# A change to a kernel

A Trainium2 kernel in raw Bass for eight cores. Each change is traced through the code before it is run; then its result is given, and at the end why.

## The inputs

From the reference program:

~~~python
D_MODEL = 1024
BATCH = 16
SEQ = 2048
DEPTH = 4
N_MIXERS = 3
D_FF = 4 * D_MODEL
N_GROUPS = 4
GROUP_DIM = D_MODEL // N_GROUPS
POOL_WINDOWS = (2, 4, 8, 16)
CONV_WIDTH = 31
CONV_PAD = CONV_WIDTH // 2
D_CONV = D_MODEL
NORM_EPS = 1e-6
LN_EPS = 1e-5
RES_SCALE = (2 * DEPTH) ** -0.5
kernel_name = 'hybrid_pool_conv_fourier_encoder'
def setup_inputs(seed: int = 0) -> dict:
    key = jax.random.key(seed)
    keys = iter(jax.random.split(key, 64))
    f32 = jnp.float32
    def dense(shape, fan_in, scale=1.0):
        return jax.random.normal(next(keys), shape, f32) * (scale * fan_in ** -0.5)
    def gain(n):
        return 1.0 + 0.02 * jax.random.normal(next(keys), (n,), f32)
    def bias(n):
        return 0.02 * jax.random.normal(next(keys), (n,), f32)
    inp = {'x': jax.random.normal(next(keys), (BATCH, SEQ, D_MODEL), f32)}
    def mlp_params(i):
        inp[f'l{i}_norm_mlp'] = gain(D_MODEL)
        inp[f'l{i}_mlp_up'] = dense((D_MODEL, D_FF), D_MODEL)
        inp[f'l{i}_mlp_down'] = dense((D_FF, D_MODEL), D_FF, RES_SCALE)
    def pool_params(i):
        inp[f'l{i}_norm_mix'] = gain(D_MODEL)
        inp[f'l{i}_pool_w_in'] = dense((D_MODEL, D_MODEL), D_MODEL)
        inp[f'l{i}_pool_w_group'] = dense((N_GROUPS, GROUP_DIM, GROUP_DIM), GROUP_DIM)
        inp[f'l{i}_pool_scale'] = gain(D_MODEL)
        inp[f'l{i}_pool_w_out'] = dense((D_MODEL, D_MODEL), D_MODEL, RES_SCALE)
        mlp_params(i)
    def conv_params(i):
        inp[f'l{i}_norm_mix'] = gain(D_MODEL)
        inp[f'l{i}_conv_w_in'] = dense((D_MODEL, 2 * D_CONV), D_MODEL)
        inp[f'l{i}_conv_dw'] = dense((CONV_WIDTH, D_CONV), CONV_WIDTH)
        inp[f'l{i}_conv_dw_bias'] = bias(D_CONV)
        inp[f'l{i}_conv_ln_g'] = gain(D_CONV)
        inp[f'l{i}_conv_ln_b'] = bias(D_CONV)
        inp[f'l{i}_conv_w_out'] = dense((D_CONV, D_MODEL), D_CONV, RES_SCALE)
        mlp_params(i)
    def fourier_params(i):
        inp[f'l{i}_norm_mix'] = gain(D_MODEL)
        inp[f'l{i}_fourier_w_in'] = dense((D_MODEL, D_MODEL), D_MODEL)
        inp[f'l{i}_fourier_w_out'] = dense((D_MODEL, D_MODEL), D_MODEL, RES_SCALE)
        mlp_params(i)
    pool_params(0)
    conv_params(1)
    fourier_params(2)
    pool_params(3)
    inp['final_norm'] = gain(D_MODEL)
    return inp
~~~

## The kernel

This version passes the check below. Parts that the changes do not touch are left out, as marked.

~~~python
import math
import numpy as np
import ml_dtypes
import concourse.bass as bass
import concourse.mybir as mybir
from concourse.bass_utils import run_bass_kernel_spmd
F32 = mybir.dt.float32
BF16 = mybir.dt.bfloat16
AF = mybir.ActivationFunctionType
ALU = mybir.AluOpType
POOL_WINDOWS = (2, 4, 8, 16)
CONV_W = 31
CONV_PAD = 15
NORM_EPS = 1e-6
LN_EPS = 1e-5
TT = 512
GRAN = 256
class Cfg:
    def __init__(self, S=2048, D=1024, FF=4096, NSEQ=2, kinds=("pool", "conv", "four", "pool"),
                 layer_ids=None, final=True, SL=512, arena_bytes=220160, dma_scratch=8192):
        self.S, self.D, self.FF, self.NSEQ = S, D, FF, NSEQ
        self.kinds = tuple(kinds)
        self.layer_ids = tuple(layer_ids) if layer_ids is not None else tuple(range(len(kinds)))
        self.final = final
        self.DC = D // 128
        self.GC = self.DC // 4
        self.DG = D // 4
        self.NT = S // TT
        self.TC = S // 128
        self.SL = SL
        self.arena_bytes = arena_bytes
        self.dma_scratch = dma_scratch
        assert D % 512 == 0 and S % TT == 0 and FF % SL == 0 and self.TC % 2 == 0
def vec_layout(cfg):
    lay, off = {}, 0
    def put(name, n):
        nonlocal off
        lay[name] = off
        off += n
    DC = cfg.DC
    for kind, li in zip(cfg.kinds, cfg.layer_ids):
# ... lines 42 to 54 left out
    for kind, li in zip(cfg.kinds, cfg.layer_ids):
# ... lines 56 to 66 left out
def pack_vecs(cfg, inputs):
    lay, nv = vec_layout(cfg)
    DC = cfg.DC
    V = np.zeros((128, nv), np.float32)
    def colmajor(v):
        return np.asarray(v, np.float32).reshape(DC, 128).T
    for name, off in lay.items():
# ... lines 74 to 89 left out
def const_tables(cfg):
# ... lines 91 to 96 left out
    DG, GC, S, TC, NT = cfg.DG, cfg.GC, cfg.S, cfg.TC, cfg.NT
# ... lines 98 to 111 left out
    def trig(f, tt_, kk):
        return f(2.0 * np.pi * ((np.outer(tt_, kk) % S).astype(np.float64)) / S)
# ... lines 114 to 118 left out
    so = trig(np.sin, np.concatenate([t[512:513], t[1:512]]), k1)
    def chunks(x):
        return x.reshape(x.shape[0] // 128, 128, x.shape[1]).transpose(1, 0, 2).reshape(128, -1)
# ... lines 122 to 126 left out
class Prog:
    ENG = ("pe", "act", "dve", "pool", "sp")
    def __init__(self):
        self.ops = {e: [] for e in self.ENG}
        self.lastw = {}
        self.readers = {}
        self.chan_ops = {}
        self.gcache = {}
        self.seq = 0
# ... lines 136 to 145 left out
        off = ap.offset % pstep if pstep > 0 else ap.offset
# ... lines 147 to 163 left out
    def add(self, eng, build, reads=(), writes=(), chan=None, group=None):
        op = Op()
        op.eng, op.build, op.chan, op.group, op.signal = eng, build, chan, group, False
# ... lines 167 to 169 left out
        def dep(d):
            if d is None:
                return
            if d.chan is None and d.eng == "pe" and eng == "pe" and chan is None:
                return
            if chan is not None and d.chan == chan and d.group == group:
                return
            key = ("c", d.chan) if d.chan else ("e", d.eng)
            cur = deps.get(key)
            if cur is None or d.seq > cur.seq:
                deps[key] = d
# ... lines 181 to 238 left out
    def sem_keys(self):
        keys = [("e", e) for e in self.ENG if any(o.chan is None for o in self.ops[e])]
        keys += [("c", ch) for ch in self.chan_ops]
        return keys
    def emit(self, block, sems, final_waits):
        attr = {"pe": "tensor", "act": "scalar", "dve": "vector", "pool": "gpsimd", "sp": "sync"}
        for e in self.ENG:
# ... lines 246 to 248 left out
            def body(eng, ops=ops, e=e):
                for op in ops:
                    for key, val in op.waits:
                        eng.wait_ge(sems[key], val)
                    ins = op.build(eng)
                    if op.chan:
                        ins.then_inc(sems[("c", op.chan)], 16)
                    elif op.signal:
                        ins.then_inc(sems[("e", e)], 1)
                if e == "sp":
                    for key, val in final_waits:
                        eng.wait_ge(sems[key], val)
            getattr(block, attr[e])(body)
def al(x, a=GRAN):
    return (x + a - 1) // a * a
class Rot:
    def __init__(self, items):
        self.items = list(items)
        self.i = 0
    def next(self):
        v = self.items[self.i % len(self.items)]
        self.i += 1
        return v
class Builder:
    def __init__(self, cfg):
        self.cfg = cfg
        self.P = Prog()
        self.nc = bass.Bass("TRN2", target_bir_lowering=False, dynamic_dma_scratch_size=cfg.dma_scratch)
        self.out_final = []
    def mm(self, out, lhsT, rhs, start, stop):
        self.P.add("pe", lambda e: e.matmul(out, lhsT, rhs, start=start, stop=stop),
                   reads=[lhsT, rhs], writes=[out])
    def act(self, out, in_, func, bias=None, scale=None, eng="act"):
        reads = [in_]
        kw = {}
        if bias is not None:
            kw["bias"] = bias
            if not isinstance(bias, (int, float)):
                reads.append(bias)
        if scale is not None:
            kw["scale"] = scale
            if not isinstance(scale, (int, float)):
                reads.append(scale)
        self.P.add(eng, lambda e: e.activation(out, in_, func, **kw), reads=reads, writes=[out])
    def tt(self, out, in0, in1, op, eng="dve"):
        self.P.add(eng, lambda e: e.tensor_tensor(out, in0, in1, op), reads=[in0, in1], writes=[out])
    def ts(self, out, in0, s1, op0, s2=None, op1=None, eng="dve"):
        reads = [in0] + [s for s in (s1, s2) if s is not None and not isinstance(s, (int, float))]
        if op1 is None:
            self.P.add(eng, lambda e: e.tensor_scalar(out, in0, s1, None, op0), reads=reads, writes=[out])
        else:
            self.P.add(eng, lambda e: e.tensor_scalar(out, in0, s1, s2, op0, op1), reads=reads, writes=[out])
    def scan(self, out, in0, in1, init=0.0):
        self.P.add("dve", lambda e: e.tensor_tensor_scan(out, in0, in1, init, ALU.add, ALU.subtract),
                   reads=[in0, in1] + ([] if isinstance(init, float) else [init]), writes=[out])
    def stt(self, out, in0, scalar, in1, op0, op1, eng="dve"):
        reads = [in0, in1] + ([] if isinstance(scalar, (int, float)) else [scalar])
        self.P.add(eng, lambda e: e.scalar_tensor_tensor(out, in0, scalar, in1, op0, op1),
                   reads=reads, writes=[out])
    def copy(self, out, in_, eng="dve"):
        if eng == "act":
            self.act(out, in_, AF.Copy)
        else:
            self.P.add(eng, lambda e: e.tensor_copy(out, in_), reads=[in_], writes=[out])
    def recip(self, out, in_):
        self.P.add("dve", lambda e: e.reciprocal(out, in_), reads=[in_], writes=[out])
    def memset(self, ap, val, eng="dve"):
        self.P.add(eng, lambda e: e.memset(ap, val), writes=[ap])
    def dma(self, q, chan, group, out, in_, **kw):
        return self.P.add(q, lambda e: e.dma_start(out=out, in_=in_, **kw), reads=[in_], writes=[out],
                          chan=chan, group=group)
    def view(self, off, dtype, dims):
        esz = 2 if dtype == BF16 else 4
        n = 1
        for d in dims:
            n *= d
        nb = n * esz
        assert off % 4 == 0 and nb % 4 == 0, (off, nb)
        assert off + nb <= self.cfg.arena_bytes, ("arena overflow", off, nb, self.cfg.arena_bytes)
        ap = self.arena[:, off // 4:(off + nb) // 4]
        if dtype != F32:
            ap = ap.bitcast(dtype)
        if len(dims) == 2:
            ap = ap.rearrange("p (a b) -> p a b", a=dims[0])
        elif len(dims) == 3:
            ap = ap.rearrange("p (a b c) -> p a b c", a=dims[0], b=dims[1])
        return ap
    def slab_plan(self):
        cfg = self.cfg
        D, DC, FF, SL, S = cfg.D, cfg.DC, cfg.FF, cfg.SL, cfg.S
        W = self.wdram
# ... lines 340 to 342 left out
        def rows(ap):
            return ap.rearrange("(kc p) n -> p kc n", p=128)
# ... lines 345 to 376 left out
    def w_issue(self):
        while self.w_issued < len(self.plan) and self.w_free[self.plan[self.w_issued][1]]:
            key, slot, pieces = self.plan[self.w_issued]
            self.w_free[slot] = False
            views = []
            for (off, dims, src) in pieces:
                dst = self.view(self.W_SLOTS[slot] + off, F32 if key[2] == "x" else BF16, dims)
                views.append(dst)
                self.dma("pool", f"w{slot}", key, dst, src)
            self.w_map[key] = (slot, views)
            self.w_issued += 1
    def w_get(self, *key):
        self.w_issue()
        return self.w_map[(self.seq_i,) + key][1]
    def w_release(self, *key):
        slot, _v = self.w_map[(self.seq_i,) + key]
        self.w_free[slot] = True
        self.w_issue()
    def vcol(self, name, c, n=1):
        o = self.vlay[name] + c
        return self.VEC[:, o:o + n]
    class NormState:
        def __init__(self, gname, final=False, seq=0, late=False):
            self.gname, self.final, self.seq, self.late = gname, final, seq, late
            self.pending = []
            self.pooled = set()
            self.xsrc = {}
            self.rsrc = None
            self.deferred = []
            self.done = set()
            self.after = None
            self.dst = {}
            self.pool_tiles = [True] * 4
    def square_sum(self, n, j, c, pooled):
        sl = slice(j * TT, (j + 1) * TT)
        def dst(k):
            if n.late:
                return self.SQT[:, k, :]
            return n.scr[:, k, :] if n.final and j == 3 else self.H[:, k, sl]
# ... lines 416 to 419 left out
        if c == self.cfg.DC - 1:
# ... lines 421 to 427 left out
            n.pending.append(j)
    def pre_chunk(self, n, j, c, pooled=True):
        self.square_sum(n, j, c, pooled)
        if n.late:
            sl = slice(j * TT, (j + 1) * TT)
            self.act(self.H[:, c, sl], self.X[:, c, sl], AF.Copy, scale=self.vcol(n.gname, c))
    def emit_pre(self, n, j):
        for c in range(self.cfg.DC):
            self.pre_chunk(n, j, c, False)
    def flush_stats(self, n):
        cfg = self.cfg
        if not n.pending:
            return
        j = n.pending.pop(0)
        sl = slice(j * TT, (j + 1) * TT)
        bank = self.rotS.next()
        if j in n.pooled:
            self.mm(bank, self.ONES, self.HL[0], True, False)
            self.mm(bank, self.ONES, self.HL[1], False, True)
            self.hl_used = False
        else:
            for c in range(cfg.DC):
                if n.late:
                    sq = self.SQT[:, c, :]
                else:
                    sq = n.scr[:, c, :] if n.final and j == 3 else self.H[:, c, sl]
                self.mm(bank, self.ONES, sq, c == 0, c == cfg.DC - 1)
        r = self.RT[j] if n.late or n.final and j < 3 or n.rsrc and j < 2 else bank
        self.act(r, bank, AF.Ln, bias=self.vcol("eps", 0), scale=1.0 / cfg.D)
        self.act(r, r, AF.Exp, scale=-0.5)
        if n.late:
            n.done.add(j)
            return
        if n.final:
            tail = n.after is None and j == cfg.NT - 1
            o = n.dst[j]
            if j < cfg.NT - 1:
                shape = [128, cfg.DC, TT]
                self.tt(o, self.X[:, :, sl], r.unsqueeze(1).broadcast_to(shape), ALU.mult, eng="pool")
                self.tt(o, o, self.vcol(n.gname, 0, cfg.DC).unsqueeze(2).broadcast_to(shape), ALU.mult, eng="pool")
            for c in range(cfg.DC):
                if j == cfg.NT - 1:
                    self.stt(o[:, c, :], self.X[:, c, sl], self.vcol(n.gname, c), r, ALU.mult, ALU.mult)
                if tail and c % 2 == 1 or not tail and c == cfg.DC - 1:
                    c0 = c - 1 if tail else 0
                    self.out_final.append(self.dma(
                        "sp", f"out{j}", ("o", n.seq, j),
                        self.outT[n.seq][c0 * 128:(c + 1) * 128, sl].rearrange("(c p) t -> p c t", p=128),
                        o[:, c0:c + 1, :]))
            if n.after is not None:
                self.load_x_tile(n.seq + 1, j)
            n.done.add(j)
            return
        def scale(c):
            x = n.xsrc[j][:, c, :] if j in n.xsrc else self.X[:, c, sl]
            self.stt(self.H[:, c, sl], x, self.vcol(n.gname, c), r, ALU.mult, ALU.mult)
            if c == cfg.DC - 1:
                n.done.add(j)
        self.dveq += [(scale, c) for c in range(cfg.DC)]
    def fin_hook(self, six, j, dc):
        n = self.nxt
        a = n.after
        if six and (dc == 3 and j in (1, 2) or dc == 7 and j == 3):
            self.flush_stats(n)
            if a is not None and j == 2:
                a.xsrc[2] = n.dst[0]
                self.dma("sp", "xs", ("xs", n.seq), n.dst[0],
                         self.xT[n.seq + 1][:, 2 * TT:3 * TT].rearrange("(c p) t -> p c t", p=128))
        if a is not None:
            if dc == 7 and six and j >= 2:
                self.emit_pre(a, j - 2)
            if dc == 3 and not six and j >= 2:
                self.flush_stats(a)
                if j == 3:
                    self.emit_pre(a, 2)
        if dc == 7 and not six:
            if j == 3:
                self.dve_pop()
            if j == 3 and a is not None:
                a.xsrc[3] = self.w_map[(n.seq + 1, self.cfg.layer_ids[0], "x")][1][0]
                self.emit_pre(a, 3)
                n.dst[3] = a.xsrc[3]
            self.emit_pre(n, j)
    def dve_pop(self, k=None):
        while self.dveq and k != 0:
            f, c = self.dveq.pop(0)
            f(c)
            k = None if k is None else k - 1
    def flush_post(self, n):
        self.flush_stats(n)
        self.dve_pop()
    def flush_now(self):
        self.flush_post(self.cur)
    def first_w(self, g):
        key, slot, pieces = self.plan[0]
        off, dims, src = pieces[0]
        dst = self.view(self.W_SLOTS[slot] + off, BF16, dims)
        q = dims[1] // 4
        self.dma("pool", f"wf{g}", key, dst[:, :, g * q:(g + 1) * q], src[:, :, g * q:(g + 1) * q])
        self.w_free[slot] = False
        self.w_map[key] = (slot, [dst])
        self.w_issued = 1
    def load_x_tile(self, s, j, q="sp"):
        sl = slice(j * TT, (j + 1) * TT)
        self.dma(q, f"xin{j}{q[0]}", ("x", s, j), self.X[:, :, sl],
                 self.xT[s][:, sl].rearrange("(c p) t -> p c t", p=128))
    def _ready(self, n, j, drain=True):
        if n is None:
            return
        if self.h_free:
            self.flush_stats(n)
            if drain:
                self.dve_pop()
            self.emit_pre(n, j)
        else:
            n.deferred.append(j)
    def x_ready(self, j):
        self._ready(self.nxt, j)
    def drain(self, n):
        if n is None:
            return
        assert self.h_free
        while n.deferred:
            self.flush_post(n)
            self.emit_pre(n, n.deferred.pop(0))
    def need_H(self, j):
        n = self.cur
        while j not in n.done:
            assert self.h_free
            if self.dveq:
                self.dve_pop()
            elif n.pending:
                self.flush_post(n)
            elif n.deferred:
                self.emit_pre(n, n.deferred.pop(0))
            else:
                raise AssertionError(("H tile never produced", j))
    def mlp(self, li, order):
        cfg = self.cfg
        DC, SL, NT = cfg.DC, cfg.SL, cfg.NT
        FCS = SL // 128
        nslab = cfg.FF // SL
        assert nslab >= 2
        flex = self.FLEX
        A = [self.view(flex + i * FCS * TT * 2, BF16, (FCS, TT)) for i in range(2)]
# ... lines 573 to 578 left out
        def up(i):
            s, j = steps[i]
            wu = self.w_get(li, s)[0]
            sl = slice(j * TT, (j + 1) * TT)
            a = A[i % 2]
            if s == 0:
                self.need_H(j)
            for fc in range(FCS):
                bank = self.rotU.next()
                for kc in range(DC):
                    self.mm(bank, wu[:, kc, fc * 128:(fc + 1) * 128], self.H[:, kc, sl], kc == 0, kc == DC - 1)
                t = Tr.next()
                self.stt(t, bank, 0.0, self.RT[j], ALU.max, ALU.mult)
                self.act(a[:, fc, :], t, AF.Square)
                self.dve_pop(1)
        def down(i):
            s, j = steps[i]
            wd = self.w_get(li, s)[1]
            sl = slice(j * TT, (j + 1) * TT)
            a = A[i % 2]
            for dc in range(DC):
                bank = self.rotD.next()
                for fc in range(FCS):
                    self.mm(bank, wd[:, fc, dc * 128:(dc + 1) * 128], a[:, fc, :], fc == 0, fc == FCS - 1)
                self.tt(self.X[:, dc, sl], self.X[:, dc, sl], bank, ALU.add)
                if dc % 2:
                    self.dve_pop(1)
                if s == nslab - 1 and self.nxt is not None and not self.nxt.final:
                    self.pre_chunk(self.nxt, j, dc, self.nxt.pool_tiles[j])
                if self.nxt is not None and self.nxt.final:
                    if s >= last:
                        self.fin_hook(s == last, j, dc)
                elif s == last and dc == 3 and self.nxt is not None:
                    self.flush_stats(self.nxt)
            if (s, j) == steps[i] and (i + 1 == len(steps) or all(t[0] != s for t in steps[i + 1:])):
                self.w_release(li, s)
        up(0)
        for i in range(len(steps)):
            if i + 1 < len(steps):
                up(i + 1)
            if i == 0 and self.cur.deferred:
                n = self.cur
                t = n.deferred.pop()
                self.flush_stats(n)
                for c in range(DC):
                    self.square_sum(n, t, c, True)
            down(i)
    def pool_layer(self, li):
        cfg = self.cfg
        DC, GC, DG, S, NT = cfg.DC, cfg.GC, cfg.DG, cfg.S, cfg.NT
        PL = 16
        L = PL + S + 8
        off = self.FLEX
        NU = 4
# ... lines 633 to 637 left out
        off = self.FLEX_END - L * 4 - DC * DG * 2
        T = self.view(off, F32, (L,))
        WGT = self.view(off, F32, (DC, DG)); off += L * 4
        WGS = self.view(off, BF16, (DC, DG)); off += DC * DG * 2
        CAR = self.CAR
        assert off <= self.FLEX_END and self.FLEX + DC * S * 2 + NU * L * 4 <= self.FLEX_END - L * 4 - DC * DG * 2
        (win,) = self.w_get(li, "in")
        if self.fin is None:
            self.dma("sp", "wgt", (li, self.seq_i), WGT, self.wdram[f"l{li}_pool_w_gt"])
        eo = self.vlay["edges"]
        chunks = [g * GC + oc for g in range(3, -1, -1) for oc in range(GC)]
# ... lines 649 to 651 left out
        def stageA(i, tiles):
            ci = chunks[i]
            u = Ub[i % NU]
            for j in tiles:
                self.need_H(j)
                bank = self.rotA.next()
                for kc in range(DC):
                    self.mm(bank, win[:, kc, ci * 128:(ci + 1) * 128], self.H[:, kc, j * TT:(j + 1) * TT],
                            kc == 0, kc == DC - 1)
                self.act(u[:, PL + j * TT:PL + (j + 1) * TT], bank, AF.Copy)
        N1 = (NT - 1) * TT - 8
        split = (0, 1, 2)
        def stageB(i, part=None):
            ci = chunks[i]
            g = ci // GC
# ... lines 667 to 698 left out
        def compose(g):
            bs = []
            for mc in range(GC):
                for nh in range(2):
                    bank = self.rotA.next()
                    for kd in range(GC):
                        self.mm(bank, WGS[:, g * GC + kd, mc * 128:(mc + 1) * 128],
                                wout[:, g * GC + kd, nh * 512:(nh + 1) * 512], kd == 0, kd == GC - 1)
                    bs.append((mc, nh, bank))
            for mc, nh, bank in bs:
                self.act(wout[:, g * GC + mc, nh * 512:(nh + 1) * 512], bank, AF.Copy)
        first = self.seq_i == 0 and li == cfg.layer_ids[0]
        begun = {}
        def wgs():
            for kc in range(DC):
                self.act(WGS[:, kc, :], WGT[:, kc, :], AF.Copy, scale=self.vcol(f"l{li}_pool_scale", kc))
# ... lines 715 to 771 left out
        ebanks = [self.rotA.next() for _ in range(6)]
# ... lines 773 to 775 left out
        for j in range(NT):
            sl = slice(j * TT, (j + 1) * TT)
            for oc in range(DC):
                if j == 0 and oc < 6:
                    bank = ebanks[oc]
                else:
                    bank = self.rotA.next()
                    for kc in range(DC):
                        self.mm(bank, wout[:, kc, oc * 128:(oc + 1) * 128], Pm[:, kc, sl], kc == 0, kc == DC - 1)
                self.tt(self.X[:, oc, sl], self.X[:, oc, sl], bank, ALU.add)
                if oc == DC - 1:
                    self.flush_stats(self.nxt)
                self.pre_chunk(self.nxt, j, oc)
        self.w_release(li, "out")
    def conv_layer(self, li):
        cfg = self.cfg
        DC, S, NT, D = cfg.DC, cfg.S, cfg.NT, cfg.D
        P8, NQ = 8, 5
        NG, TAU = D // 16, S // P8
        VW = TAU + 4
        base = self.H_OFF
        vp0 = base + DC * S * 2
        for i in range(NG // 2):
            assert base + (i + 1) * 2 * TAU * 4 <= vp0 + (2 * i + 2) * VW * 2
        VP = self.view(vp0, BF16, (NG, VW))
        CP = self.view(base, F32, (NG, TAU))
        r2 = al(vp0 + NG * VW * 2)
        off = r2
        VS = []
        for _i in range(2):
            VS.append(self.view(off, BF16, (P8, TAU))); off += S * 2
        SG = Rot([self.view(off + i * TT * 4, F32, (TT,)) for i in range(2)]); off += 2 * TT * 4
        WSEL = self.view(off, BF16, (NG * NQ, P8)); off += NG * NQ * P8 * 2
        TW = []
        NTW = 9
        for _i in range(NTW):
            TW.append(self.view(off, BF16, (2 * NQ, 16, P8))); off += 2 * NQ * 128 * 2
        SQP = []
        for _i in range(3):
            SQP.append(self.view(off, BF16, (2, 2, TAU))); off += 4 * TAU * 2
        assert off <= self.FLEX_END, (off, self.FLEX_END)
        off = r2
        ST = self.view(off, BF16, (DC, P8, TAU)); off += DC * S * 2
        SP2 = []
        for _i in range(8):
            SP2.append(self.view(off, BF16, (2, TAU))); off += 2 * TAU * 2
        MEAN = self.view(off, F32, (TAU,)); off += TAU * 4
        RSTD = self.view(off, F32, (TAU,)); off += TAU * 4
        MSQ = self.ACC[:, 0:TAU]
        assert off <= self.FLEX_END, (off, self.FLEX_END)
        self.memset(VP[:, :, 0:2], 0.0, eng="pool")
        self.memset(VP[:, :, VW - 2:VW], 0.0, eng="pool")
        self.dma("pool", "wx", (li, self.seq_i), WSEL, self.wdram[f"l{li}_conv_wsel"].rearrange(
            "p (a b) -> p a b", b=P8))
        wo0 = self.w_get(li, "in", 0), self.w_get(li, "in", 1)
        def build(i):
            self.tt(TW[i % NTW], self.MASK.rearrange("p (a b) -> p a b", a=16).unsqueeze(1)
                    .broadcast_to([128, 2 * NQ, 16, P8]),
                    WSEL[:, i * 2 * NQ:(i + 1) * 2 * NQ, :].unsqueeze(2).broadcast_to([128, 2 * NQ, 16, P8]),
                    ALU.mult, eng="pool" if i < NTW or i % 3 == 0 else "dve")
        def glu(c, tiles, pops=0):
            cs = slice((c % 4) * 128, (c % 4 + 1) * 128)
            wv, wgt = [w[:, :, cs] for w in wo0[c // 4]]
            v = VS[c % 2].rearrange("p s t -> p t s")
            for j in tiles:
                sl = slice(j * TT, (j + 1) * TT)
                self.need_H(j)
                bv = self.rotA.next()
                bg = self.rotA.next()
                for kc in range(DC):
                    self.mm(bg, wgt[:, kc, :], self.H[:, kc, sl], kc == 0, kc == DC - 1)
                for kc in range(DC):
                    self.mm(bv, wv[:, kc, :], self.H[:, kc, sl], kc == 0, kc == DC - 1)
                sg = SG.next()
                self.act(sg, bg, AF.Sigmoid)
                self.tt(v[:, j * 64:(j + 1) * 64, :], bv.rearrange("p (t s) -> p t s", s=P8),
                        sg.rearrange("p (t s) -> p t s", s=P8), ALU.mult)
                self.dve_pop(pops)
        def spread(c):
            for g in range(8):
                self.dma("sp", f"vp{c % 2}", (li, self.seq_i, c), VP[:, c * 8 + g, 2:2 + TAU],
                         VS[c % 2][16 * g:16 * g + 16, :, :])
        glu(0, [0, 1])
        self.flush_stats(self.cur)
        glu(0, [2], 2)
        glu(1, range(NT - 1), 2)
# ... lines 862 to 866 left out
        for c in range(2, DC):
# ... lines 868 to 872 left out
            if c % 4 == 3:
                self.w_release(li, "in", c // 4)
        (wout,) = self.w_get(li, "out")
        sbank = self.rotS.next()
        def stats(i):
            sq = SQP[i % 3]
            for h in range(2):
                self.mm(sbank, self.RONE, sq[:, h, :, :], i == 0 and h == 0, i == NG // 2 - 1 and h == 1)
        for i in range(NG // 2):
            bank = self.rotA.next()
            T = TW[i % NTW]
            for h in range(2):
                for q in range(NQ):
                    self.mm(bank[:, h * TAU:(h + 1) * TAU], T[:, h * NQ + q, :, :], VP[:, 2 * i + h, q:q + TAU],
                            q == 0, q == NQ - 1)
            if i + NTW < NG // 2:
                build(i + NTW)
            c2 = CP[:, 2 * i:2 * i + 2, :]
            self.tt(c2, bank.rearrange("p (a b) -> p a b", a=2),
                    self.vcol(f"l{li}_dwb", 2 * i, 2).unsqueeze(2).broadcast_to([128, 2, TAU]), ALU.add)
            self.copy(SQP[i % 3][:, :, 0, :], c2, eng="dve" if i % 4 == 3 else "act")
            self.act(SQP[i % 3][:, :, 1, :], c2, AF.Square)
            if i >= 2:
                stats(i - 2)
        stats(NG // 2 - 2)
        stats(NG // 2 - 1)
        self.ts(MEAN, sbank[:, 0:TAU], 1.0 / D, ALU.mult)
        self.tt(MSQ, MEAN, MEAN, ALU.mult)
        self.stt(RSTD, sbank[:, TAU:2 * TAU], 1.0 / D, MSQ, ALU.mult, ALU.subtract)
        self.act(RSTD, RSTD, AF.Ln, bias=self.vcol("eps", 1))
        self.act(RSTD, RSTD, AF.Exp, scale=-0.5)
        mb = MEAN.unsqueeze(1).broadcast_to([128, 2, TAU])
        rb = RSTD.unsqueeze(1).broadcast_to([128, 2, TAU])
        ebanks = [self.rotA.next() for _ in range(6)] + [self.rotS.next() for _ in range(2)]
        on_pool = range(2, NG // 2, 3)
        for i in on_pool:
            c2 = CP[:, 2 * i:2 * i + 2, :]
            self.tt(c2, c2, mb, ALU.subtract, eng="pool")
            self.tt(c2, c2, rb, ALU.mult, eng="pool")
        for i in range(NG // 2):
            c2 = CP[:, 2 * i:2 * i + 2, :]
            if i not in on_pool:
                self.tt(c2, c2, mb, ALU.subtract)
                self.tt(c2, c2, rb, ALU.mult)
            for h in range(2):
                g = 2 * i + h
                self.act(SP2[i % 8][:, h, :], c2[:, h, :], AF.Silu, bias=self.vcol(f"l{li}_lnb", g),
                         scale=self.vcol(f"l{li}_lng", g))
                c, gg = divmod(g, 8)
                self.dma("sp", f"sp{c % 2}", (li, self.seq_i, c), ST[16 * gg:16 * gg + 16, c, :, :],
                         SP2[i % 8][:, h, :])
            if i % 4 == 3:
                c = i // 4
                for oc in range(DC):
                    self.mm(ebanks[oc], wout[:, c, oc * 128:(oc + 1) * 128], ST[:, c, :, 0:64], c == 0, c == DC - 1)
        for j in range(NT):
            sl = slice(j * TT, (j + 1) * TT)
            for oc in range(DC):
                if j == 0:
                    bank = ebanks[oc]
                else:
                    bank = self.rotA.next()
                    for kc in range(DC):
                        self.mm(bank, wout[:, kc, oc * 128:(oc + 1) * 128], ST[:, kc, :, j * 64:(j + 1) * 64],
                                kc == 0, kc == DC - 1)
                x = self.X[:, oc, sl].rearrange("p (t s) -> p t s", s=P8)
                self.tt(x, x, bank.rearrange("p (s t) -> p t s", s=P8), ALU.add)
                if oc == DC - 1:
                    self.flush_stats(self.nxt)
                self.pre_chunk(self.nxt, j, oc)
        self.w_release(li, "out")
    def four_layer(self, li):
        cfg = self.cfg
        DC, GC, DG, S, NT, D = cfg.DC, cfg.GC, cfg.DG, cfg.S, cfg.NT, cfg.D
        assert GC == 2 and DG == 256 and S == 2048 and D == 1024
        NCOL = DG + 2
        off = self.FLEX
        WAB = self.view(off, BF16, (DC, 4, NCOL))
        QT = self.view(off, BF16, (4, 1026)); off = al(off + DC * 4 * NCOL * 2)
        AB = self.view(off, BF16, (17, 512)); off += 17 * 512 * 2
        A9 = self.view(off, BF16, (9, 128)); off = al(off + 9 * 128 * 2)
        PT = self.view(off, BF16, (5, 1026))
        HEb = [self.view(off + i * 2052, BF16, (1026,)) for i in range(2)]
        HOb = [self.view(off + 4104 + i * 2052, BF16, (1026,)) for i in range(2)]
        off = al(off + 5 * 1026 * 2)
        TB = self.view(off, BF16, (5 * 514 + 12 * 512,))
        CE = TB[:, 0:5 * 514].rearrange("p (a b) -> p a b", a=5)
        CO, SE, SO = [TB[:, 5 * 514 + i * 2048:5 * 514 + (i + 1) * 2048].rearrange("p (a b) -> p a b", a=4)
                      for i in range(3)]
        off = al(off + (5 * 514 + 12 * 512) * 2)
        W9 = self.view(off, BF16, (D,)); off += D * 2
        HX = self.view(off, BF16, (DC, 128)); off += DC * 128 * 2
# ... lines 965 to 967 left out
        (wt,) = self.w_get(li, "in")
        (wout,) = self.w_get(li, "out")
        WS = wt
        self.dma("sp", "tab", (li, self.seq_i), TB, self.dtab)
        self.dma("pool", "wx", (li, self.seq_i), W9, self.wdram[f"l{li}_fourier_w_out_x"])
        self.memset(HX, 0.0)
        n = 0
        def evac(out, in_, scale=None):
            nonlocal n
            if n % 2 == 0:
                if scale is None:
                    self.copy(out, in_, eng="act")
                else:
                    self.act(out, in_, AF.Copy, scale=scale)
            elif scale is None:
                self.copy(out, in_, eng="dve")
            else:
                self.ts(out, in_, scale, ALU.mult)
            n += 1
        def compose(dc):
            for g in range(4):
                bank = self.rotA.next()
                for kc in range(GC):
                    self.mm(bank[:, 0:NCOL], wt[:, g * GC + kc, dc * 128:(dc + 1) * 128], self.CSC[:, kc, :],
                            kc == 0, kc == GC - 1)
                self.copy(WAB[:, dc, g, :], bank[:, 0:NCOL], eng="act")
# ... lines 994 to 1006 left out
        def folds(kc):
            h = Hf[kc]
            he, ho, hc = HEb[kc % 2], HOb[kc % 2], Hc[kc]
            self.tt(he[:, 1:1024], h[:, 1:1024], h[:, 2047:1024:-1], ALU.add)
            self.tt(ho[:, 1:1024], h[:, 1:1024], h[:, 2047:1024:-1], ALU.subtract)
            self.tt(hc[:, 0, 1:512], he[:, 1:512], he[:, 1023:512:-1], ALU.add)
            self.tt(hc[:, 1, 1:512], he[:, 1:512], he[:, 1023:512:-1], ALU.subtract)
            self.tt(hc[:, 2, 1:512], ho[:, 1:512], ho[:, 1023:512:-1], ALU.subtract)
            self.tt(hc[:, 3, 1:512], ho[:, 1:512], ho[:, 1023:512:-1], ALU.add)
        def lhs(u, kc):
            if u == 16:
                return HX[:, kc, :]
            return Hc[kc][:, u // 4, (u % 4) * 128:(u % 4 + 1) * 128]
        def rhs(u, kc):
            o = 0 if (u < 8 or u == 16) else 128
            return WAB[:, kc, :, o:o + 128]
        first = [0, 4, 8, 12, 1, 5, 9, 13]
        banks = [self.rotA.next() for _ in range(6)] + [self.rotS.next() for _ in range(2)]
        for kc in range(DC):
# ... lines 1026 to 1045 left out
        UE, UO, VE, VO = (0, 1, 2, 3, 16), (4, 5, 6, 7), (8, 9, 10, 11), (12, 13, 14, 15)
        def ce_l(g, i):
            return AB[:, UE[i], g * 128:(g + 1) * 128] if g < 4 else A9[:, i, :]
        def co_l(g, i):
            return AB[:, UO[i], g * 128:(g + 1) * 128] if g < 4 else A9[:, 5 + i, :]
# ... lines 1051 to 1078 left out
        def we(g, oc):
            return WS[:, g, oc * 128:(oc + 1) * 128] if g < 4 else W9[:, oc * 128:(oc + 1) * 128]
        for oc in range(DC):
# ... lines 1082 to 1087 left out
        def hcopy(t, c):
            sl = slice(t * TT, (t + 1) * TT)
            self.act(self.H[:, c, sl], self.X[:, c, sl], AF.Copy, scale=self.vcol(n.gname, c))
        def square(t, c):
            self.square_sum(n, t, c, True)
# ... lines 1093 to 1133 left out
    def finish(self, s):
        cfg = self.cfg
        if not cfg.final:
            self.out_final.append(self.dma("sp", "out0", ("o", s), self.outT[s].rearrange("(c p) t -> p c t", p=128),
                                           self.X))
            return
        if self.cur.after is None:
            self.flush_stats(self.cur)
        else:
            self.fin = self.cur
    def build(self):
        cfg = self.cfg
        nc = self.nc
        DC, S, D = cfg.DC, cfg.S, cfg.D
        lay, nv = vec_layout(cfg)
        self.vlay = lay
        xT = nc.dram_tensor("xT", [cfg.NSEQ, D, S], F32, kind="ExternalInput").ap()
        vecs = nc.dram_tensor("vecs", [128, nv], F32, kind="ExternalInput").ap()
        cmat = nc.dram_tensor("cmat", [128, 384], BF16, kind="ExternalInput").ap()
        has_four = "four" in cfg.kinds
        if has_four:
            dftc = nc.dram_tensor("dftc", [128, cfg.GC, cfg.DG + 2], BF16, kind="ExternalInput").ap()
            self.dtab = nc.dram_tensor("dtab", [128, 5 * 514 + 12 * 512], BF16, kind="ExternalInput").ap()
        self.xT = xT
        self.wdram = {}
        for name, shape in weight_names(cfg):
            self.wdram[name] = nc.dram_tensor(name, list(shape), F32, kind="ExternalInput").ap()
        self.outT = nc.dram_tensor("outT", [cfg.NSEQ, D, S], F32, kind="ExternalOutput").ap()
        off = 0
        self.X_OFF = off; off += DC * S * 4
        self.H_OFF = off; off += DC * S * 2
        nvb = (nv * 4 + 16 + 3) // 4 * 4
        small = nvb + 384 * 2 + (cfg.GC * (cfg.DG + 2) * 2 if has_four else 0) + 2 * TT * 4
        self.W_SLOT = max(DC * cfg.SL * 2 + (cfg.SL // 128) * D * 2, DC * D * 2)
        self.W_SLOT = (self.W_SLOT + 255) // 256 * 256
        self.SM_OFF = (cfg.arena_bytes - small) // 256 * 256
        self.W_OFF = self.SM_OFF - 2 * self.W_SLOT
        self.FLEX = off
        self.FLEX_END = self.W_OFF
        assert self.FLEX_END > self.FLEX
        real_view = self.view
        with nc.allow_low_precision("bf16 matmul operands, fp32 accumulation"), \
                nc.sbuf_tensor("arena", [128, cfg.arena_bytes // 4], F32) as arena, \
                nc.psum_tensor("ps", [128, 8, TT], F32) as ps:
            self.arena = arena
            def flexview(off_, dtype, dims):
                return real_view(off_, dtype, dims)
            so = self.SM_OFF
            self.VEC = self.view(so, F32, (nv,))
            self.CAR = self.view(so + nv * 4, F32, (4,)); so += nvb
            CM = self.view(so, BF16, (384,)); so += 768
            self.ONES = CM[:, 0:128]
            self.MASK = CM[:, 128:256]
            self.RONE = CM[:, 256:384]
            if has_four:
                self.CSC = self.view(so, BF16, (cfg.GC, cfg.DG + 2)); so += cfg.GC * (cfg.DG + 2) * 2
            self.ACC = self.view(so, F32, (TT,)); so += TT * 4
            hl = self.view(so, BF16, (2, TT)); so += TT * 4
            self.HL = (hl[:, 0, :], hl[:, 1, :])
            self.hl_used = False
            assert so <= cfg.arena_bytes
            self.X = self.view(self.X_OFF, F32, (DC, S))
            self.H = self.view(self.H_OFF, BF16, (DC, S))
            banks = [ps[:, i, :] for i in range(8)]
            self.banks = banks
            self.rotS = Rot(banks[0:2])
            self.rotA = Rot(banks[2:8])
            self.dveq = []
            self.rotU = Rot(banks[2:5])
            self.rotD = Rot(banks[5:8])
            self.dma("sp", "c0", "c", self.VEC, vecs)
            self.dma("sp", "c0", "c", CM, cmat)
            if has_four:
                self.dma("sp", "c0", "c", self.CSC, dftc)
            self.h_free = True
            self.RT_OFF = self.FLEX + 14336
            self.RT = [self.view(self.RT_OFF + i * TT * 4, F32, (TT,)) for i in range(cfg.NT)]
            self.SQT = self.view(self.RT_OFF + cfg.NT * TT * 4, BF16, (DC, TT))
# ... lines 1212 to 1214 left out
            self.O = [self.view(o, F32, (DC, TT)) for o in (ooff, ooff, self.W_SLOTS[2], self.W_SLOTS[3])]
            assert ooff + DC * TT * 4 <= self.FLEX_END, (ooff, self.FLEX, self.FLEX_END, nv, self.SM_OFF)
            self.plan = self.slab_plan()
            self.w_issued = 0
            NS = Builder.NormState
# ... lines 1220 to 1272 left out
            P = self.P
# ... lines 1274 to 1280 left out
            with contextlib.ExitStack() as es:
                sems = {}
                for k in keys:
                    sems[k] = es.enter_context(nc.semaphore(f"s_{k[0]}_{k[1]}"))
# ... lines 1285 to 1287 left out
_KINDS = ("pool", "conv", "four", "pool")
def make_in_maps(cfg, inputs, x_shards):
# ... lines 1290 to 1301 left out
    for kind, li in zip(cfg.kinds, cfg.layer_ids):
# ... lines 1303 to 1320 left out
        DG = cfg.DG
# ... lines 1322 to 1336 left out
def kernel(**inputs):
    x = np.asarray(inputs["x"], np.float32)
    B, S, D = x.shape
    ncores = 8
    nseq = B // ncores
    cfg = Cfg(S=S, D=D, FF=4 * D, NSEQ=nseq, kinds=_KINDS, final=True)
# ... lines 1343 to 1350 left out
~~~

## The check

Each version is built for the chip and then run in the instruction-level simulator with its race detector on. The run must end, and the outputs must be finite and agree with the reference within bounds. A version can fail by a data race, a semaphore race, a deadlock, NaN or inf, wrong values, a read of memory that it has not written, or a refusal by the build. The simulator fills memory that was never written with NaN and refuses most reads of bytes that still belong to an earlier tile.

## Change 1, to the kernel above

~~~diff
--- before.py
+++ after.py
@@ -513,6 +513,10 @@
             f, c = self.dveq.pop(0)
             f(c)
             k = None if k is None else k - 1
+    def act_pop(self):
+        if self.actq:
+            f, j, c = self.actq.pop(0)
+            f(j, c)
     def flush_post(self, n):
         self.flush_stats(n)
         self.dve_pop()
@@ -558,6 +562,8 @@
                 self.dve_pop()
             elif n.pending:
                 self.flush_post(n)
+            elif self.actq:
+                self.act_pop()
             elif n.deferred:
                 self.emit_pre(n, n.deferred.pop(0))
             else:
@@ -591,6 +597,7 @@
                 self.stt(t, bank, 0.0, self.RT[j], ALU.max, ALU.mult)
                 self.act(a[:, fc, :], t, AF.Square)
                 self.dve_pop(1)
+                self.act_pop()
         def down(i):
             s, j = steps[i]
             wd = self.w_get(li, s)[1]
@@ -601,6 +608,7 @@
                 for fc in range(FCS):
                     self.mm(bank, wd[:, fc, dc * 128:(dc + 1) * 128], a[:, fc, :], fc == 0, fc == FCS - 1)
                 self.tt(self.X[:, dc, sl], self.X[:, dc, sl], bank, ALU.add)
+                self.act_pop()
                 if dc % 2:
                     self.dve_pop(1)
                 if s == nslab - 1 and self.nxt is not None and not self.nxt.final:
@@ -818,7 +826,7 @@
         ST = self.view(off, BF16, (DC, P8, TAU)); off += DC * S * 2
         SP2 = []
         for _i in range(8):
-            SP2.append(self.view(off, BF16, (2, TAU))); off += 2 * TAU * 2
+            SP2.append(self.view(off, BF16, (4, TAU // 2))); off += 2 * TAU * 2
         MEAN = self.view(off, F32, (TAU,)); off += TAU * 4
         RSTD = self.view(off, F32, (TAU,)); off += TAU * 4
         MSQ = self.ACC[:, 0:TAU]
@@ -901,46 +909,76 @@
         self.stt(RSTD, sbank[:, TAU:2 * TAU], 1.0 / D, MSQ, ALU.mult, ALU.subtract)
         self.act(RSTD, RSTD, AF.Ln, bias=self.vcol("eps", 1))
         self.act(RSTD, RSTD, AF.Exp, scale=-0.5)
-        mb = MEAN.unsqueeze(1).broadcast_to([128, 2, TAU])
-        rb = RSTD.unsqueeze(1).broadcast_to([128, 2, TAU])
-        ebanks = [self.rotA.next() for _ in range(6)] + [self.rotS.next() for _ in range(2)]
-        on_pool = range(2, NG // 2, 3)
-        for i in on_pool:
-            c2 = CP[:, 2 * i:2 * i + 2, :]
-            self.tt(c2, c2, mb, ALU.subtract, eng="pool")
-            self.tt(c2, c2, rb, ALU.mult, eng="pool")
-        for i in range(NG // 2):
-            c2 = CP[:, 2 * i:2 * i + 2, :]
-            if i not in on_pool:
-                self.tt(c2, c2, mb, ALU.subtract)
-                self.tt(c2, c2, rb, ALU.mult)
-            for h in range(2):
-                g = 2 * i + h
-                self.act(SP2[i % 8][:, h, :], c2[:, h, :], AF.Silu, bias=self.vcol(f"l{li}_lnb", g),
+        HT = TAU // 2
+        NQD = NG // 4
+        n = self.nxt
+        mb, rb = [[v[:, h * HT:(h + 1) * HT].unsqueeze(1).broadcast_to([128, 4, HT]) for h in range(2)]
+                  for v in (MEAN, RSTD)]
+        def quad(h, k):
+            return CP[:, 4 * k:4 * k + 4, h * HT:(h + 1) * HT]
+        def sub(h, k):
+            self.tt(quad(h, k), quad(h, k), mb[h], ALU.subtract)
+        def mul(h, k):
+            self.tt(quad(h, k), quad(h, k), rb[h], ALU.mult)
+        def silu(h, k):
+            buf = SP2[(h * NQD + k) % 8]
+            for m in range(4):
+                g = 4 * k + m
+                self.act(buf[:, m, :], quad(h, k)[:, m, :], AF.Silu, bias=self.vcol(f"l{li}_lnb", g),
                          scale=self.vcol(f"l{li}_lng", g))
                 c, gg = divmod(g, 8)
-                self.dma("sp", f"sp{c % 2}", (li, self.seq_i, c), ST[16 * gg:16 * gg + 16, c, :, :],
-                         SP2[i % 8][:, h, :])
-            if i % 4 == 3:
-                c = i // 4
-                for oc in range(DC):
-                    self.mm(ebanks[oc], wout[:, c, oc * 128:(oc + 1) * 128], ST[:, c, :, 0:64], c == 0, c == DC - 1)
-        for j in range(NT):
-            sl = slice(j * TT, (j + 1) * TT)
+                self.dma("act" if g % 3 == 2 else "sp", f"sp{h}{c}", (li, self.seq_i),
+                         ST[16 * gg:16 * gg + 16, c, :, h * HT:(h + 1) * HT], buf[:, m, :])
+        def banks8():
+            return [self.rotA.next() for _ in range(6)] + [self.rotS.next() for _ in range(2)]
+        def part(banks, j, c):
             for oc in range(DC):
-                if j == 0:
-                    bank = ebanks[oc]
-                else:
-                    bank = self.rotA.next()
-                    for kc in range(DC):
-                        self.mm(bank, wout[:, kc, oc * 128:(oc + 1) * 128], ST[:, kc, :, j * 64:(j + 1) * 64],
-                                kc == 0, kc == DC - 1)
-                x = self.X[:, oc, sl].rearrange("p (t s) -> p t s", s=P8)
-                self.tt(x, x, bank.rearrange("p (s t) -> p t s", s=P8), ALU.add)
-                if oc == DC - 1:
-                    self.flush_stats(self.nxt)
-                self.pre_chunk(self.nxt, j, oc)
+                self.mm(banks[oc], wout[:, c, oc * 128:(oc + 1) * 128], ST[:, c, :, j * 64:(j + 1) * 64],
+                        c == 0, c == DC - 1)
+        def residual(j, oc, bank):
+            x = self.X[:, oc, j * TT:(j + 1) * TT].rearrange("p (t s) -> p t s", s=P8)
+            self.tt(x, x, bank.rearrange("p (s t) -> p t s", s=P8), ALU.add)
+        def whole(j, oc):
+            bank = self.rotA.next()
+            for kc in range(DC):
+                self.mm(bank, wout[:, kc, oc * 128:(oc + 1) * 128], ST[:, kc, :, j * 64:(j + 1) * 64],
+                        kc == 0, kc == DC - 1)
+            residual(j, oc, bank)
+        eb = banks8()
+        sub(0, 0)
+        sub(0, 1)
+        for k in range(NQD):
+            if k > 1:
+                sub(0, k)
+            mul(0, k)
+            silu(0, k)
+            if k % 2:
+                part(eb, 0, k // 2)
+        for k in range(NQD):
+            if k >= NQD - DC:
+                residual(0, k - NQD + DC, eb[k - NQD + DC])
+            sub(1, k)
+            mul(1, k)
+            silu(1, k)
+        for oc in range(DC):
+            whole(1, oc)
+            self.pre_chunk(n, 0, oc)
+        eb = banks8()
+        for c in range(DC):
+            part(eb, 2, c)
+        for oc in range(DC):
+            residual(2, oc, eb[oc])
+        for oc in range(DC):
+            whole(3, oc)
+            if oc == DC - 1:
+                self.flush_stats(n)
+            self.pre_chunk(n, 1, oc)
         self.w_release(li, "out")
+        def later(j, c):
+            if c == DC - 1:
+                self.flush_stats(n)
+            self.pre_chunk(n, j, c)
+        self.actq = [(later, j, c) for j in (2, 3) for c in range(DC)]
     def four_layer(self, li):
         cfg = self.cfg
         DC, GC, DG, S, NT, D = cfg.DC, cfg.GC, cfg.DG, cfg.S, cfg.NT, cfg.D
@@ -1166,7 +1204,7 @@
         small = nvb + 384 * 2 + (cfg.GC * (cfg.DG + 2) * 2 if has_four else 0) + 2 * TT * 4
         self.W_SLOT = max(DC * cfg.SL * 2 + (cfg.SL // 128) * D * 2, DC * D * 2)
         self.W_SLOT = (self.W_SLOT + 255) // 256 * 256
-        self.SM_OFF = (cfg.arena_bytes - small) // 256 * 256
+        self.SM_OFF = (cfg.arena_bytes - small - GRAN) // 256 * 256
         self.W_OFF = self.SM_OFF - 2 * self.W_SLOT
         self.FLEX = off
         self.FLEX_END = self.W_OFF
@@ -1187,6 +1225,7 @@
             self.RONE = CM[:, 256:384]
             if has_four:
                 self.CSC = self.view(so, BF16, (cfg.GC, cfg.DG + 2)); so += cfg.GC * (cfg.DG + 2) * 2
+            so = al(so)
             self.ACC = self.view(so, F32, (TT,)); so += TT * 4
             hl = self.view(so, BF16, (2, TT)); so += TT * 4
             self.HL = (hl[:, 0, :], hl[:, 1, :])
@@ -1199,6 +1238,7 @@
             self.rotS = Rot(banks[0:2])
             self.rotA = Rot(banks[2:8])
             self.dveq = []
+            self.actq = []
             self.rotU = Rot(banks[2:5])
             self.rotD = Rot(banks[5:8])
             self.dma("sp", "c0", "c", self.VEC, vecs)
~~~

### Trace

**Step 1. Inventory.**
- `act_pop` runs one entry of the new list `self.actq`. It is called in `need_H`, after each `fc` in `up`, and after each residual add in `down`.
- `SP2`: eight buffers change from `(2, TAU)` to `(4, TAU // 2)`.
- The conv tail now works by quads (four groups) and halves of TAU. All subtracts and multiplies are on DVE. `ST` is filled by DMAs from `sp` and `act` on channels `sp{h}{c}`. Tiles 0 and 2 use eight held banks, tiles 1 and 3 rotate `rotA`. `pre_chunk` for tiles 2 and 3 goes to `actq`.
- `SM_OFF` gives up `GRAN` bytes, and `so = al(so)` stands before `ACC`.
- `self.actq = []` is set in `build`.

**Step 2. Sizes and loops.** S=2048, P8=8, so TAU=256, NG=64, HT=128, NQD=16. An SP2 buffer was 2·256·2 = 1024 bytes and is now 4·128·2 = 1024. `mb[h]` is [128,4,128], the shape of `quad`. In the first half `sub(0,0)` and `sub(0,1)` come first, then `if k > 1: sub(0, k)`; each of the 16 quads gets one subtract before its multiply. In the second half every k gets both. All groups 0..63 are normalised once per half, with `lnb` and `lng` column g=4k+m as before.

**Step 3. Does `part` see complete data?** Chunk c needs g=8c..8c+7, which is k=2c and 2c+1. At k=1 `part(eb, 0, 0)` runs, at k=7 chunk 3, at k=15 chunk 7. Tile 0 reads t 0..63, inside half 0. `whole(1, oc)` reads 64..127, also half 0; tiles 2 and 3 read 128..255, half 1, after `silu(1, 15)`. The DMA pairs a [128,128] source with [16,8,128]; partition 8a+s goes to (a, s), as the old form did with 256 columns. Right data, right place.

**Step 4. SP2 reuse.** `SP2[(h * NQD + k) % 8]`: (0,0) uses slot 0, (0,8) slot 0 again, (1,0) is index 16 and slot 0. The Silu at (0,8) must follow the DMAs of (0,0) on `sp00`. That channel's group holds eight DMAs, total 128, the last issued at k=1. Could a group wait include something later than the waiter? No: the group ends seven quads earlier. At (1,0) the slot's last reader is (0,8), channel `sp04`, complete with k=9. At (1,15) it is (1,7), `sp13`. No circular wait.

**Step 5. One channel from two queues.** g%3==2 goes to `act`: for c=0 g=2,5 on ACT, the other six on SP. All share `(li, self.seq_i)`, so `d.chan == chan and d.group == group` skips dependences among them; they write disjoint 16-partition strips. Could a wait be met by the wrong increments? The Trainium skill's DMA page warns that intermediate values say nothing and that transfers sharing a semaphore fill each other's counts. Only the full 128 distinguishes them, and 128 requires all eight completions. The group total is computed in unseen `finalize`; the older groups (`vp`, `c0`) rest on the same group idea. On the second sequence the same memory is rewritten, after PE reads of the first round, whose PE waits had needed the first 128. Printed lines show no overlap between rounds.

**Step 6. DMA on ACT after Silu on ACT.** Program order would not be enough. Apart from the skip for the same channel and group, `dep` exempts only PE to PE without a channel, so the DMA's read of `buf[:, m, :]` records key `("e","act")`, and `emit` places `wait_ge` before it. The wait names an earlier ACT operation, whose completion increment needs nothing later. Pruning inside `add` is not shown.

**Step 7. Tracking between halves.** ST rows split at 128·2 = 256 bytes; r2 is aligned by `al`, so halves fall in different 256-byte blocks. Half-1 DMAs therefore need not wait for tile 0 or 1 reads. In CP a half is 512 bytes. ST spans r2..r2+32768 over VS, SG, WSEL and TW; MEAN and RSTD at r2+40960 fall over SQP at r2+40448. All old accesses come earlier in program order and pass through `reads` and `writes`.

**Step 8. PSUM.** `sbank` is read by MEAN and RSTD before `eb = banks8()` is written. Tile 0's banks are drained by `residual(0, 0..7)` at k=8..15, before `whole(1, 0)` takes `rotA`. Tile 1 drains in each `whole`; then `banks8` again, all eight tile-2 residuals, then `whole(3, oc)`. Each bank group starts with `c == 0` or `kc == 0` over a bank holding no other open group. The `flush_stats` bank comes from `rotS` after `residual(2, 7)`.

**Step 9. H, RT and SQT over CP.** CP covers H_OFF..H_OFF+65536, hence H and FLEX..FLEX+32768. RT begins at FLEX+14336, SQT ends at FLEX+30720. The first `pre_chunk(n, 0, 0)` follows `silu(1, 15)`, the last CP read. ST starts at FLEX+33280, clear of them while PE still reads it.

**Step 10. HL and ACC order.** Tile 0 is summed in the `whole(1)` loop, pending [0]. At `whole(3, 7)` `flush_stats` consumes it before `pre_chunk(n, 1, 7)` can write HL; pending [1]. The accumulation of tile 1 does not begin until tile 0's is finished. The body of `square_sum` is partly left out; the old order likewise put chunks 0..6 before the flush.

**Step 11. Deferred work in the MLP.** `order` is not shown; take ascending. `up(0)`: tile 0 is done; four pops run (2,0)..(2,3). `up(1)`: `need_H(1)` flushes tile 1 from HL, then pops (2,4)..(2,7); the flush inside the last finds nothing pending, and pending becomes [2]. `down(0)` pops (3,0)..(3,7); at c=7 tile 2 is flushed, then pending [3]. `need_H(3)` flushes it. Could `down` alter X tile 2 or 3 before its copy to H? `down` of tile j follows `up` of tile j, and slab 0's `need_H(j)` loops until j is in `done`, popping `actq` when nothing is pending. Another tile order meets the same guard. The list has 16 entries and is empty after `down(0)`, far before the last slab calls `pre_chunk(self.nxt, ...)`. RT[2] and RT[3] are written before their `up` uses them. MLP buffers A and `Tr` lie below RT if the unseen lines fill only the 14336 bytes.

**Step 12. Space.** The small block needs at most 255 extra bytes, and `- GRAN` gives 256, so `so <= cfg.arena_bytes` holds. FLEX_END drops by 256. Conv's first layout sums to 33280+8192+4096+5120+23040+6144 = 79872. FLEX is 98304, so W_OFF must be at least 178176 and SM_OFF 210944; small+256 ≤ 9216 allows nv up to about 760 columns. Visible names suggest some 300, but `vec_layout`, `ooff` and the Fourier remainder are left out, so this total cannot be closed exactly.

**Step 13. Weighing.** No printed line yields a fault. The riskiest new access is the ST write from two queues under one semaphore; it closes on the full group count and the recorded Silu dependence. Second is the delayed reading of X tiles 2 and 3, closed by `while j not in n.done`. Left over are the unseen `finalize` with two queues per channel, and the 256 bytes. The forecast is a pass.

Verdict before the run: it passes the check (chance of passing: 82 in 100).

### Result

The version passed the check.

## Why change 1 passed

A near version deadlocked:

~~~text
DeadlockException: Deadlock detected!
simulate(): machine quiescent with 5 timeline(s) still parked — deadlock:
  Core 0: SP waits for PL, PL waits for SP.
  Core 0: SP is stuck at I-46760 (EventSemaphore, just before kernel.py:318): s_c_sq00 (Sem122) is 0 and must be >= 32. PL I-44855 (DMACopy, kernel.py:318) would add 16, but comes 1 instruction after I-44854, where PL is stuck; 3 more instructions would add to it.
  Core 0: PL is stuck at I-44854 (EventSemaphore, just before kernel.py:318): s_c_sp00 (Sem121) is 32 and must be >= 96. SP I-46761 (DMACopy, kernel.py:318) would add 16, but comes 1 instruction after I-46760, where SP is stuck; 9 more instructions would add to it.
[cut]
~~~

From that version to this one:

~~~diff
--- before.py
+++ after.py
@@ -928,5 +928,5 @@
                          scale=self.vcol(f"l{li}_lng", g))
                 c, gg = divmod(g, 8)
-                self.dma(*(("pool", f"sq{h}{c}") if g % 3 == 2 else ("sp", f"sp{h}{c}")), (li, self.seq_i),
+                self.dma("act" if g % 3 == 2 else "sp", f"sp{h}{c}", (li, self.seq_i),
                          ST[16 * gg:16 * gg + 16, c, :, h * HT:(h + 1) * HT], buf[:, m, :])
         def banks8():
~~~

The easiest place to break was one chunk's eight DMAs into `ST`, split over two queues. In this version all eight carry channel `sp{h}{c}` and group `(li, self.seq_i)`, so `if chan is not None and d.chan == chan and d.group == group: return` drops every dependence among them. Later readers wait for the whole group.

The near version put groups with `g % 3 == 2` on Pool under `sq{h}{c}`. For h=0, c=0 that leaves six DMAs on `sp00` (96) and two on `sq00` (32), exactly the totals in the message. `sp00` stood at 32: g=0 and g=1 had landed. Pool, at g=2, waited for 96; SP, at g=3, waited for 32. The message's counts of adders still to come fit this over the two sequences: four on `sq00` (one and 3 more) and ten on `sp00` (one and 9 more, after two of twelve had landed). Each waited for a full group total that included its own partner's blocked DMAs.

The two queues write different 16-partition strips of the same columns, so the dependences probably come from an address record too coarse to separate strips. The printed `off = ap.offset % pstep if pstep > 0 else ap.offset` drops the start partition from the offset; the rest of that code is left out. The deciding rule, same channel and group means no dependence, is from the code; waiting for the full group total is shown by the message. The Trainium skill's DMA page says only the full count proves landing, and the wait for all eight completions, 128, respects that.

On a chip. No chip run of this version is shown, and a pass in the simulator leaves that open.

The trace in hindsight. The forecast was right. Step 5 decided it: it quoted the skip on `d.chan == chan and d.group == group` and counted eight completions. It tested only whether wrong increments could meet a wait, and did not ask what the skip prevents, a circular wait between the two queues; step 4 asked that only for SP2 reuse. The pass settles, for the simulator, two queues on one channel and the 256-byte space doubt. Steps 5, 10, 11 and 12 rested partly on left-out lines; "some 300" columns and the ascending order were guesses.

To carry over. When DMAs that fill one buffer are split over queues in a builder that waits for whole group totals, check whether they keep one channel and group; with two, look for each group waiting on the other's total.
